# A change to a kernel

A Trainium2 kernel in Tile. Each change is traced through the code before it is run; then its result is given, and at the end why.

## The inputs

From the reference program:

~~~python
D_MODEL = 1024
BATCH = 1
SEQ = 2048
DEPTH = 2
CHUNK = 64
MIX_WIDTH = D_MODEL
ATT_HEADS = 8
ATT_HEAD_DIM = 64
ATT_WIDTH = ATT_HEADS * ATT_HEAD_DIM
LEFT_CHUNKS = 8
BAND = (LEFT_CHUNKS + 1) * CHUNK
REL_CLIP = 256
RET_HEADS = 4
RET_HEAD_DIM = 128
RET_WIDTH = RET_HEADS * RET_HEAD_DIM
SPLIT_WIDTHS = (ATT_WIDTH, ATT_WIDTH, ATT_WIDTH, ATT_WIDTH,
                RET_WIDTH, RET_WIDTH, RET_WIDTH, RET_WIDTH)
IN_WIDTH = sum(SPLIT_WIDTHS)
EPS = 1e-6
ROPE_BASE = 10000.0
NEG_INF = -1e30
kernel_name = "hybrid_chunked_attn_retention"
_drawn_inputs = setup_inputs
def setup_inputs(seed: int = 0) -> dict:
    key = jax.random.key(seed)
    kx, kg, ki, ko, kb, kf = jax.random.split(key, 6)
    x = jax.random.normal(kx, (BATCH, SEQ, D_MODEL), jnp.float32)
    positions = jnp.arange(SEQ, dtype=jnp.int32)
    norm_gain = 1.0 + 0.02 * jax.random.normal(kg, (DEPTH, D_MODEL), jnp.float32)
    w_in = jax.random.normal(ki, (DEPTH, D_MODEL, IN_WIDTH), jnp.float32) * D_MODEL ** -0.5
    w_out = jax.random.normal(ko, (DEPTH, MIX_WIDTH, D_MODEL), jnp.float32) * MIX_WIDTH ** -0.5
    rel_bias = 0.1 * jax.random.normal(kb, (DEPTH, ATT_HEADS, 2 * REL_CLIP + 1), jnp.float32)
    final_gain = 1.0 + 0.02 * jax.random.normal(kf, (D_MODEL,), jnp.float32)
    return {"x": x, "positions": positions, "norm_gain": norm_gain, "w_in": w_in,
            "w_out": w_out, "rel_bias": rel_bias, "final_gain": final_gain}
def setup_inputs(seed=0):
    import zlib
    import numpy as np
    out = dict(_drawn_inputs(seed))
    spreads = {}
    factors = {'rel_bias': 8.0, 'final_gain': 2.703}
    for name, (base, spread) in spreads.items():
        noise = np.random.default_rng([zlib.crc32(name.encode()), seed]).standard_normal(out[name].shape)
        drawn = base * np.exp(spread * noise) if base else spread * noise
        out[name] = __import__('jax').numpy.asarray(drawn.astype(out[name].dtype))
    for name, factor in factors.items():
        out[name] = (out[name] * factor).astype(out[name].dtype)
    return out
~~~

## The kernel

This version passes the check below. Parts that the changes do not touch are left out, as marked.

~~~python
from contextlib import ExitStack
import concourse.bass as bass
import concourse.tile as tile
from concourse import mybir
from concourse.masks import make_identity
from concourse._compat import with_exitstack
F16 = mybir.dt.float16
BF16 = mybir.dt.bfloat16
F32 = mybir.dt.float32
I32 = mybir.dt.int32
AF = mybir.ActivationFunctionType
ALU = mybir.AluOpType
AX = mybir.AxisListType
PSUM = bass.MemoryType.PSUM
DRAM = bass.MemoryType.DRAM
P = 128
EPS = 1e-6
# ... lines 18 to 22 left out
def hybrid_trunk(ctx: ExitStack, tc: tile.TileContext, x, pos, gain, gcol, w_in, w_out, rel, fgain,
                 invf, dmask, dcol, out):
    nc = tc.nc
    SEQ, D = x.shape
    DEPTH = w_in.shape[0]
    KT = D // P
    NT = SEQ // P
    NS = SEQ // 512
    NSW = 4
    act, dve, pool, pe, sp = nc.scalar, nc.vector, nc.gpsimd, nc.tensor, nc.sync
    E = mybir.EngineType
    ctx.enter_context(tc.manual_schedule(engines={E.PE, E.Activation, E.DVE, E.Pool}))
    cp = ctx.enter_context(tc.tile_pool(name="cp", bufs=1))
    b1 = ctx.enter_context(tc.tile_pool(name="b1", bufs=1))
# ... lines 37 to 43 stand in the diff
    psS = ctx.enter_context(tc.tile_pool(name="psS", bufs=1, space=PSUM))
    psR = ctx.enter_context(tc.tile_pool(name="psR", bufs=4, space=PSUM))
    warm = cp.tile([P, 1], F32, tag="warm", name="warm")
    pool.memset(warm, 0.0)
    act.activation(warm, warm, AF.Sin)
    ones = cp.tile([P, 1], BF16, tag="ones", name="ones")
    pool.memset(ones, 1.0)
    ident = cp.tile([P, P], F32, tag="ident", name="ident")
    make_identity(nc, ident)
    mhalf = cp.tile([P, 1], F32, tag="mhalf", name="mhalf")
    pool.memset(mhalf, -0.5)
# ... lines 55 to 60 stand in the diff
    TWO_PI = 6.283185307179586
    P1 = TWO_PI * 4096.0
    PA, PB, PC, PD = 25600.0, 134.0, 1.921875, 84.0 / 16384.0
    PE_ = P1 - PA - PB - PC - PD
    QA = 6.28125
    QB = round((TWO_PI - QA) * 2.0 ** 21) / 2.0 ** 21
# ... lines 67 to 69 left out
    def tables(n, wk):
        ang, k, r, k2 = wk
        pi = k2.bitcast(I32)
# ... lines 73 to 76 left out
        def mulsub(dst, kk, c):
            dve.scalar_tensor_tensor(out=dst, in0=kk, scalar=-c, in1=dst, op0=ALU.mult, op1=ALU.add)
        def rnd(dst, src, mul):
            dve.tensor_scalar(dst, src, mul, MAGIC, op0=ALU.mult, op1=ALU.add)
            dve.tensor_scalar(dst, dst, -MAGIC, None, op0=ALU.add)
# ... lines 82 to 90 left out
        dve.tensor_tensor(k2, k2, ang, op=ALU.add)
# ... lines 92 to 100 left out
        dve.tensor_tensor(k, k, ang, op=ALU.add)
        dve.tensor_scalar(k, k, HALF_PI, PI_CL, op0=ALU.add, op1=ALU.min)
# ... lines 103 to 108 left out
        for hf in range(2):
            sl = slice(hf * 64, hf * 64 + 64)
            cs = slice(hf * 256, hf * 256 + 256)
            sp.dma_start(tab_d[n][0, 0:64, cs], k2[sl, :])
            sp.dma_start(tab_d[n][0, 64:128, cs], k2[sl, :])
            sp.dma_start(tab_d[n][1, 0:64, cs], ang[sl, :])
            sp.dma_start(tab_d[n][1, 64:128, cs], r[sl, :])
        tab_done.add(n)
        yield
    TAB_STEPS = 19
    class St:
        pass
# ... lines 121 to 127 stand in the diff
        if ig is not None:
            dve.tensor_tensor(i.bitcast(F32), i.bitcast(F32), ig, op=ALU.mult)
        return s.bitcast(F32), i.bitcast(F32)
    gains = {}
    def gain_load(l):
        g = gains[l]
        g.b = cp.tile([P, D], F32, tag="gb", name=f"gb{l}")
        sp.dma_start(g.b, gain[l:l + 1, :].to_broadcast([P, D]))
    def gain_scale(l):
        g = gains[l] = St()
        m = b2.tile([P, KT], F32, tag="gsq", name=f"gsq{l}")
        ss = b2.tile([P, 1], F32, tag="gss", name=f"gss{l}")
        gk = gsb[:, l * KT:(l + 1) * KT]
        dve.tensor_tensor_reduce(out=m, in0=gk, in1=gk, scale=1.0, scalar=0.0, op0=ALU.mult, op1=ALU.add, accum_out=ss)
        ss = lowp(ss, f"g{l}")
        yield
        s_, i_ = norm_scale(allsum(ss, f"g{l}", 2.0 ** -60), f"g{l}", None, -1)
        g.i = b2.tile([P, 1], F32, tag="gi", name=f"gi{l}")
        g.m = b2.tile([P, 1], F32, tag="gm", name=f"gm{l}")
        g.e = b2.tile([P, 1], F32, tag="ge", name=f"ge{l}")
        dve.tensor_copy(g.i, i_)
# ... lines 149 to 155 stand in the diff
            act.activation(t_, t_, AF.Copy, scale=b[:, 0:1])
        return t_
    hT = {}
    ring = {}
    def rms(xt, m, e, nm, junk):
        ss = b2.tile([P, 1], F32, tag="ss", name=f"ss{nm}", bufs=4)
        act.activation(junk, xt, AF.Square, accum_out=ss)
        return rms_of(ss, m, e, nm)
    def rms_of(ss, m, e, nm):
        dve.tensor_scalar(ss, ss, m, e, op0=ALU.mult, op1=ALU.add)
        rs = b2.tile([P, 1], F32, tag="rs", name=f"rs{nm}", bufs=4)
        pool.tensor_tensor(rs, ss, mhalf, op=ALU.pow)
        return rs
    def hT_of(l, n):
        if (l, n) not in hT:
            hT[l, n] = (hp.tile([P, KT, 512], F16, tag="hTh", name=f"hTh{l}_{n}"),
                        hp.tile([P, KT, 512], F16, tag="hTl", name=f"hTl{l}_{n}"))
        return hT[l, n]
    def norm(l, t, xt, rows=None):
        n, a = divmod(t, 4)
        hT_of(l, n)
        hh, hl = (h_[:, :, a * P:(a + 1) * P] for h_ in hT[l, n])
        nm = f"n{l}_{t}"
        rs = rms(xt.rearrange("p (k c) -> p k c", c=P), gains[l].m, gains[l].e, nm, hh)
        yield
        dve.scalar_tensor_tensor(out=xt, in0=xt, scalar=rs[:, 0:1], in1=gains[l].b, op0=ALU.mult, op1=ALU.mult)
        yield
        rw = split_rows(xt, nm, rows)
# ... lines 184 to 186 left out
    def split_rows(xt, nm, rows=None, s_=None):
# ... lines 188 to 198 left out
        sp.dma_start_transpose(out=dh, in_=rows[0])
        sp.dma_start_transpose(out=dl, in_=rows[1])
    class Tok:
# ... lines 202 to 212 left out
        def tr(self):
            self.pt = []
            for h in range(2):
                pt = psR.tile([P, KT // 2, P], F32, tag="small", name=f"pt{self.nm}_{h}")
                for kt in range(KT // 2):
                    c = (h * KT // 2 + kt) * P
                    pe.transpose(pt[:, kt, :], self.x[:, c:c + P], ident)
                self.pt.append(pt)
        def hi(self):
            if self.rows:
                self.rw = (b2.tile([P, 1280], F16, tag="sc", name=f"rh{self.nm}")[:, 0:D],
                           b2.tile([P, 1280], F16, tag="pq", name=f"rl{self.nm}")[:, 0:D])
                act.activation(self.rw[0], self.x, AF.Copy)
                return
            for h in range(2):
                act.activation(self.hh[:, h * KT // 2:(h + 1) * KT // 2, :], self.pt[h], AF.Copy)
        def lo(self):
            if self.rows:
                dve.tensor_tensor(self.rw[1], self.x, self.rw[0], op=ALU.subtract)
                return
            for h in range(2):
                ks = slice(h * KT // 2, (h + 1) * KT // 2)
                dve.tensor_tensor(self.hl[:, ks, :], self.pt[h], self.hh[:, ks, :], op=ALU.subtract)
        def dma(self):
            transpose_rows(self.rw, self.hh, self.hl)
    TSEC = (0, 1, 4, 5)
    VSEC = (2, 6, 3, 7)
    def load_sec(src, nm, halves=False):
        v = src.rearrange("(k p) c -> p k c", p=P)
        if not halves:
            st = w4.tile([P, KT, P], F32, tag="w4", name=f"st{nm}")
# ... lines 244 to 250 stand in the diff
    keep = lambda i: i
    def sumsq(sts, nm, dst):
        m1 = b2.tile([P, len(sts)], F32, tag="m1", name=f"m1{nm}", bufs=4)
        for i, (st, k0, k1) in enumerate(sts):
            act.activation(st if dst is None else dst[:, k0:k1, :], st, AF.Square, accum_out=m1[:, i:i + 1])
        if len(sts) == 2:
            dve.tensor_tensor(m1[:, 0:1], m1[:, 0:1], m1[:, 1:2], op=ALU.add)
        return m1[:, 0:1]
    def lowp(m1, nm):
        mb = b2.tile([P, 1], BF16, tag="mb", name=f"mb{nm}", bufs=4)
        dve.tensor_copy(mb, m1)
        return mb
    def allsum(mb, nm, lo=2.0 ** -60, ps=None):
        if ps is None:
            ps = psR.tile([P, 512], F32, tag="small", name=f"ms{nm}")
        pe.matmul(ps[:, 0:1], ones.to_broadcast([P, P]), mb, start=True, stop=True)
        m2 = b2.tile([P, 1], F32, tag="m2", name=f"m2{nm}")
        dve.tensor_scalar(m2, ps[:, 0:1], lo, None, op0=ALU.max)
        return m2
    def convert(sts, dh, dl, s_):
        for (st, k0, k1) in sts:
            act.activation(dh[:, k0:k1, :], st, AF.Copy, scale=s_[:, 0:1])
        yield
        for (st, k0, k1) in sts:
            dve.scalar_tensor_tensor(out=dl[:, k0:k1, :], in0=st, scalar=s_[:, 0:1], in1=dh[:, k0:k1, :],
                                     op0=ALU.mult, op1=ALU.subtract)
        yield
    class Grp:
        tdone = 0
        vdone = 0
    def T_units(g, iv, nm, j):
# ... lines 282 to 297 stand in the diff
            g.h = b3.tile([P, 4, KT, P], F16, tag="wh", name=f"wh{self.nm}")
            g.l = b3.tile([P, 4, KT, P], F16, tag="wl", name=f"wl{self.nm}")
        def load(self, j):
            o = TSEC[j] * 512 + self.s * P
            self.sts.append(load_sec(w_in[self.l, :, o:o + P], f"{self.nm}{j}", self.halves))
        def square(self, j):
            nm = f"{self.nm}{j}"
            self.sq[j] = lowp(sumsq(self.sts[j], nm, self.g.h[:, j]), nm)
        def scale(self, j):
            nm = f"{self.nm}{j}"
            self.sv[j], self.iv[j] = norm_scale(allsum(self.sq[j], nm), nm, gains[self.l].i)
        def split(self, j):
            g, iv, nm = self.g, self.iv, self.nm
            yield from convert(self.sts[j], g.h[:, j], g.l[:, j], self.sv[j])
            g.tdone = j + 1
            T_units(g, iv, nm, j)
    def prep_T(l, s, g, halves=False, w=None):
        w = w or Sections(l, s, g, halves)
        w.load(0)
        yield
        for j in range(4):
            if j < 3:
                w.load(j + 1)
            yield
            w.square(j)
            yield
            yield
            yield
# ... lines 326 to 340 stand in the diff
        g.vh = b3.tile([P, KT, 512], F16, tag="wh", name=f"wh{nm}")
        g.vl = b3.tile([P, KT, 512], F16, tag="wl", name=f"wl{nm}")
        c0 = s * P
        sts = []
        def ld(j):
            o = VSEC[j] * 512 + c0
            sts.append(load_sec(w_in[l, :, o:o + P], f"{nm}{j}"))
        def sq(j):
            return sumsq(sts[j], f"{nm}{j}", g.vh[:, :, j * P:(j + 1) * P])
        def cv(j, s_):
            return convert(sts[j], g.vh[:, :, j * P:(j + 1) * P], g.vl[:, :, j * P:(j + 1) * P], s_)
        def rest(k):
            for _ in range(k):
# ... lines 354 to 357 left out
        iv = [None] * 3
        m1 = [None] * 2
        for j in range(2):
            yield
            m1[j] = lowp(sq(j), f"{nm}{j}")
            yield from rest(3)
            m = allsum(m1[j], f"{nm}{j}")
            sv, iv[j] = norm_scale(m, f"{nm}{j}", gains[l].i)
            yield from cv(j, sv)
            ld(2 + j)
        yield from rest(1)
        m2 = sq(2)
        yield
        yield from rest(1)
        m3 = sq(3)
        dve.tensor_tensor(m2, m2, m3, op=ALU.add)
        m2 = lowp(m2, f"{nm}2")
        yield
        yield from rest(2)
        m = allsum(m2, f"{nm}2")
        sv, iv[2] = norm_scale(m, f"{nm}2", gains[l].i)
        for _ in V_units(l, s, g, iv, nm):
            pass
        yield from cv(2, sv)
        yield from cv(3, sv)
        g.vdone = 4
    def prep_V_next(l, g):
        nm = f"V{l}_0"
# ... lines 386 to 394 stand in the diff
        hi, lo = ([w_[:, :, j * P:(j + 1) * P] for j in range(4)] for w_ in (g.vh, g.vl))
        m = [lowp(sumsq(sts[j], f"{nm}{j}", hi[j]), f"{nm}{j}") for j in range(2)]
        yield
        m2, m3 = (sumsq(sts[j], f"{nm}{j}", hi[j]) for j in (2, 3))
        dve.tensor_tensor(m2, m2, m3, op=ALU.add)
        m.append(lowp(m2, f"{nm}2"))
# ... lines 401 to 412 stand in the diff
        nm = f"O{l}"
        mm = b2.tile([P, 1], F32, tag="omax", name=f"omax{nm}")
        st = load_sec(w_out[l, :, 0:P], f"{nm}m0")
        for j in range(KT):
            yield
            m1 = sumsq(st, f"{nm}m{j}", None)
            if j + 1 < KT:
                st = load_sec(w_out[l, :, (j + 1) * P:(j + 2) * P], f"{nm}m{j + 1}")
            if j == 0:
                dve.tensor_copy(mm, m1)
            else:
                dve.tensor_tensor(mm, mm, m1, op=ALU.add)
        mm = lowp(mm, nm)
        for _ in range(4):
            yield
        m = allsum(mm, nm)
        sv, iv = norm_scale(m, nm)
        go.os = b2.tile([P, 1], F32, tag="o_s", name=f"o_s{l}")
        go.oi = b2.tile([P, 1], F32, tag="o_i", name=f"o_i{l}")
        dve.tensor_copy(go.os, sv)
        dve.tensor_copy(go.oi, iv)
        yield
    def prep_O(l, c, g, go):
        nm = f"O{l}_{c}"
        g.vh = b3.tile([P, KT, 512], F16, tag="wh", name=f"wh{nm}")
        g.vl = b3.tile([P, KT, 512], F16, tag="wl", name=f"wl{nm}")
        sts = [load_sec(w_out[l, :, c * 512:c * 512 + P], f"{nm}0")]
        yield
        for j in range(4):
            if j < 3:
                o = c * 512 + (j + 1) * P
                sts.append(load_sec(w_out[l, :, o:o + P], f"{nm}{j + 1}"))
            yield from convert(sts[j], g.vh[:, :, j * P:(j + 1) * P], g.vl[:, :, j * P:(j + 1) * P], go.os)
    toep = {}
    NH = 4 * 2 * DEPTH
    rel_d = dp.tile([NH, RELW + 1], F32, tag="rel_d", name="rel_d")
    def rel_reverse():
# ... lines 450 to 456 stand in the diff
                           channel_multiplier=1)
        sp.dma_start(rl[0:NH, 0:RELW], rel)
        yield
        ps = psR.tile([P, c8, NH], F32, tag="small", name="rlt")
        for c in range(c8):
            pe.transpose(ps[:, c, :], rl[0:NH, c * P:(c + 1) * P], ident[0:NH, 0:NH])
        dve.tensor_copy(rt, ps)
        yield
        for hf in range(2):
            pr = psR.tile([P, c8 // 2, P], F32, tag="small", name=f"rlr{hf}")
            for c in range(c8 // 2):
                pe.matmul(pr[0:NH, c, :], rt[:, c8 - 1 - hf * c8 // 2 - c, :], anti, start=True, stop=True)
# ... lines 469 to 472 left out
    def bias_scratch(l, s):
        for hh in range(2):
            h = 2 * s + hh
            d = dp.tile([P * RELW], F32, tag=f"toep{h % 4}", name=f"toep{l}_{h}")
# ... lines 477 to 499 left out
    def later(k, fn):
        deferred.append([k, fn])
# ... lines 502 to 510 left out
    def dense_T(l, s, n, g, st):
        hh, hl = hT[l, n]
        nm = f"{l}_{s}_{n}"
        st.tabc = b1.tile([P, 512], F32, tag="tabc", name=f"tabc{nm}")
        st.tabs = b1.tile([P, 512], F32, tag="tabs", name=f"tabs{nm}")
        def tab_load():
            while n not in tab_done:
                pull(1)
            sp.dma_start(st.tabc, tab_d[n][0])
            sp.dma_start(st.tabs, tab_d[n][1])
        def evacuate(j, ps):
            if j == 0:
                st.q = b2.tile([P, 2, 2, 512], F16, tag="q", name=f"q{nm}")
                qq = b1.tile([P, 2, 512], F16, tag="qq", name=f"qq{nm}")
                act.activation(qq[:, 0, :], ps, AF.Copy, scale=2.0 ** -16)
                dve.scalar_tensor_tensor(out=qq[:, 1, :], in0=ps, scalar=2.0 ** -16, in1=qq[:, 0, :], op0=ALU.mult,
                                         op1=ALU.subtract)
# ... lines 528 to 530 left out
            elif j == 1:
                st.k = b3.tile([P, 2, 512], F16, tag="k", name=f"k{nm}")
                kk = b1.tile([P, 2, 512], F16, tag="swp", name=f"kk{nm}")
                kh, kl = kk[:, 0, :], kk[:, 1, :]
                act.activation(kh, ps, AF.Copy, scale=2.0 ** -16)
                dve.scalar_tensor_tensor(out=kl, in0=ps, scalar=2.0 ** -16, in1=kh, op0=ALU.mult, op1=ALU.subtract)
                sp.dma_start(st.k[0:64, 0, :], kh[0:64, :])
                sp.dma_start(st.k[64:128, 1, :], kh[64:128, :])
# ... lines 539 to 556 stand in the diff
                    if first:
                        later(1, tab_load)
                else:
                    st.rk = rot
                    later(5 if first else 2, swap)
        first = (l, s, n) == (0, 0, 0)
        if first:
            ps = [psD.tile([P, 512], F32, tag="dense", name=f"dT{nm}_{j}") for j in range(2)]
            for (j, a) in ((0, 0), (0, 1), (0, 2), (1, 0), (1, 1), (1, 2), (0, 3), (1, 3)):
                cs = slice(a * P, (a + 1) * P)
                m = 0
                for (w_, h_) in ((g.h, hh), (g.h, hl), (g.l, hh)):
                    for kt in range(KT):
                        pe.matmul(ps[j][:, cs], w_[:, j, kt, :], h_[:, kt, cs], start=(m == 0), stop=(m == 23))
                        m += 1
                yield
            for j in range(2):
                evacuate(j, ps[j])
                yield
        for j in range(2 if first else 0, 4):
            if j == 2 and not first:
                tab_load()
            if first:
                ps = psR.tile([P, 512], F32, tag="small", name=f"dT{nm}_{j}")
            else:
                ps = psD.tile([P, 512], F32, tag="dense", name=f"dT{nm}_{j}")
# ... lines 583 to 585 left out
            for kt in range(KT):
                for (w_, h_) in ((g.h, hh), (g.h, hl), (g.l, hh)):
                    pe.matmul(ps, w_[:, j, kt, :], h_[:, kt, :], start=(m == 0), stop=(m == 23))
                    m += 1
                    if m in (8, 16) or (m == 24 and first):
                        yield
            evacuate(j, ps)
            yield
    def dense_V(l, s, n, g, st):
        hh, hl = hT[l, n]
        nm = f"{l}_{s}_{n}"
        st.v = b3.tile([P, 4, 2, 129], F16, tag="v", name=f"v{nm}")
        pool.memset(st.v[:, :, :, 64:65], 1.0)
        st.rv, st.g = [], []
        while g.vdone < 4:
            pull(1)
        for a in range(4):
            ps = psD.tile([P, 512], F32, tag="dense", name=f"dV{nm}_{a}")
            m = 0
            for kt in range(KT):
                for (w_, h_) in ((g.vh, hh), (g.vl, hh), (g.vh, hl)):
                    pe.matmul(ps, h_[:, kt, a * P:(a + 1) * P], w_[:, kt, :], start=(m == 0), stop=(m == 23))
# ... lines 608 to 623 stand in the diff
    def attention(l, s, n, g, st, prev):
        units = []
        for a in range(4):
            for hx in range(2):
                units.append((a, hx))
        ya = {}
        def qk(a, hx):
            u = St()
            u.a, u.hx = a, hx
            u.nm = f"{l}_{s}_{n}_{a}_{hx}"
# ... lines 634 to 636 left out
            S = psS.tile([P, 1024], F32, tag="S", name=f"S{u.nm}")
            cs = slice(a * P, (a + 1) * P)
            cuts = sorted({0, nb} | {j for j in range(nb) if u.kts[j] == (st, 0) or j == 4})
            for j0, j1 in zip(cuts, cuts[1:]):
# ... lines 641 to 643 left out
                pe.matmul(o, st.q[:, hx, 0, cs], k_, start=True, stop=False)
                pe.matmul(o, st.q[:, hx, 1, cs], k_, start=False, stop=True)
            v = b2.tile([P, 640], F32, tag="sc", name=f"sc{u.nm}")[:, 0:w]
            m = b2.tile([P, 1], F32, tag="mq", name=f"mq{u.nm}")
            dve.tensor_tensor_reduce(out=v, in0=S[:, 0:w], in1=g.bias[hx][:, 640 - w:640], scale=1.0, scalar=-3.0e38,
                                     op0=ALU.add, op1=ALU.max, accum_out=m)
            dve.tensor_scalar(m, m, g.nc[:, 0:1], LN_PSC, op0=ALU.mult, op1=ALU.add)
            act.activation(v, v, AF.Exp, bias=m[:, 0:1], scale=g.c[:, 0:1])
            pq = b2.tile([P, 1280], F16, tag="pq", name=f"pq{u.nm}")
            act.activation(pq[:, 0:w], v, AF.Copy)
# ... lines 654 to 657 left out
        def pv(u):
            t = 4 * n + u.a
            o = psR.tile([P, 512], F32, tag="small", name=f"o{u.nm}")
            for b, (q_, a_) in enumerate(u.kts):
# ... lines 662 to 665 left out
            def out_():
                rl = b2.tile([P, 1], F32, tag="rl", name=f"rl{u.nm}")
                dve.reciprocal(rl, o[:, 64:65])
# ... lines 669 to 677 left out
            later(1, out_)
        ret = retention(l, s, n, g, st)
        for i, (a, hx) in enumerate(units):
            flow(1)
            u = qk(a, hx)
            yield
            if i % 2 == 0:
                next(ret, None)
            yield
            if i % 2 == 1:
# ... lines 688 to 693 stand in the diff
            nm = f"{l}_{s}_{t}"
# ... lines 695 to 721 stand in the diff
            pool.tensor_tensor(ss, ss, mhalf, op=ALU.pow)
            def fin(t=t, a=a, r2=r2, ss=ss, nm=nm):
                y = b1.tile([P, P], F32, tag="yr", name=f"yr{nm}")
                dve.scalar_tensor_tensor(out=y, in0=r2[:, 0:P], scalar=ss[:, 0:1], in1=st.g[a][:, P:256],
                                         op0=ALU.mult, op1=ALU.mult)
                sp.dma_start(y_d[t][:, 512 + s * P:512 + (s + 1) * P], y)
            later(2, fin)
            yield
    def y_load(l, t):
        u = St()
        u.nm = f"y{l}_{t}"
        u.t = t
        if t < 8:
            u.y = w4.tile([P, D], F32, tag="w4", name=f"yy{u.nm}")
        else:
            u.y = b2.tile([P, D], F32, tag="q", name=f"yy{u.nm}")
        sp.dma_start(u.y, y_d[t])
        return u
    def x_load(l, u):
        if l + 1 == DEPTH or u.t < 12:
            f = (hT[l, 0] if l + 1 == DEPTH else hT_of(l + 1, NS - 1))[u.t // 2 % 2].rearrange("p k c -> p (k c)").bitcast(F32)
            u.x = f[:, u.t % 2 * D:(u.t % 2 + 1) * D]
        else:
            u.x = w4.tile([P, D], F32, tag="w4", name=f"xx{u.nm}")
        sp.dma_start(u.x, x[u.t * P:(u.t + 1) * P, :] if l == 0 else x_d[u.t])
    def y_scale(l, u, go):
        m = b2.tile([P, 1], F32, tag="ym", name=f"ym{u.nm}")
        u.rows = (b2.tile([P, 1280], F16, tag="sc", name=f"rh{u.nm}")[:, 0:D],
                  b2.tile([P, 1280], F16, tag="pq", name=f"rl{u.nm}")[:, 0:D])
# ... lines 751 to 757 left out
    def y_turn(u):
        if u.t + 1 == NT:
            u.h, u.lo = (b2.tile([P, 10, P], F16, tag="pT", name=f"y{c}{u.nm}")[:, 0:KT, :] for c in "hl")
        else:
            u.h = b1.tile([P, KT, P], F16, tag=("qq", "tabc")[u.t % 2], name=f"yh{u.nm}")
            u.lo = b1.tile([P, KT, P], F16, tag=("swp", "tabs")[u.t % 2], name=f"yl{u.nm}")
# ... lines 764 to 766 left out
            return rms(xt, 1.0 / D, EPS, f"f{t}", psS.tile([P, D], F32, tag="S", name=f"fj{t}"))
# ... lines 768 to 773 left out
    def residual(l, t, xt, at, rows, on_pe):
        hh, hl = (h_[:, :, t % 4 * P:(t % 4 + 1) * P] for h_ in hT_of(l, t // 4))
        nm = f"n{l}_{t}"
# ... lines 777 to 780 left out
            u.x = xt if on_pe or rows else psS.tile([P, D], F32, tag="S", name=f"xn{nm}")
            dve.scalar_tensor_tensor(out=u.x, in0=xt, scalar=u.rs[:, 0:1], in1=gains[l].b, op0=ALU.mult, op1=ALU.mult)
        def turn():
            u.p = psS.tile([P, KT, P], F32, tag="S", name=f"pt{nm}")
            for kt in range(KT):
                pe.transpose(u.p[:, kt, :], xt[:, kt * P:(kt + 1) * P], ident)
        def halves():
# ... lines 788 to 800 left out
    def final_half(t, xt, c):
        lo, hi = xt[:, 0:512], xt[:, 512:1024]
        junk = psS.tile([P, D], F32, tag="S", name=f"fj{t}_{c}")
# ... lines 804 to 815 left out
        act.activation(lo, lo, AF.Copy, scale=rs[:, 0:1])
# ... lines 817 to 831 left out
    def wout(l, go, gc, us, wT=None):
        end = l + 1 == DEPTH
        halves = [(t, c) for t in range(NT) for c in range(2)]
# ... lines 835 to 837 left out
        for r in range(6 * NT):
# ... lines 839 to 855 left out
            if i % 3 == 0:
                ps = psD.tile([P, 512], F32, tag="dense", name=f"dO{l}_{t}_{c}")
            for m in range(8 * (i % 3), 8 * (i % 3) + 8):
                kt, w = divmod(m, 3)
                h_, w_ = ((u.h, gc[c].vh), (u.h, gc[c].vl), (u.lo, gc[c].vh))[w]
# ... lines 861 to 876 left out
        push((fn() for fn in rest), len(rest))
# ... lines 878 to 880 left out
    def push(gen, steps):
        bg.append([gen, steps])
    def pull(k):
        for _ in range(k):
# ... lines 885 to 891 left out
    def drain(gen):
        for _ in gen:
# ... lines 894 to 899 left out
    def run(gen, att, thirds):
        left = thirds
        for _ in gen:
            tick()
            if att[0] is not None and next(att[0], att) is att:
                att[0] = None
            ring["att_done"] = att[0] is None
            todo = sum(max(b[1], 0) for b in bg)
            if todo == 0 and bg:
                todo = 1
# ... lines 910 to 916 stand in the diff
                next(nx[t - 3])
            yield
            if t - 2 in nx:
                next(nx[t - 2])
            if t - 3 in nx:
                next(nx[t - 3])
            yield
            if t - 1 in xt:
                nx[t - 1] = norm(0, t - 1, xt[t - 1])
# ... lines 926 to 932 stand in the diff
    xb = b3.tile([P, 2, D], F32, tag="wl", name="xb")
    xs0 = [xa[:, 0, :], xa[:, 1, :], xb[:, 0, :], xb[:, 1, :]]
    states = {}
    st0 = states[0, 0, 0] = St()
    g00 = grp(0, 0)
# ... lines 938 to 944 left out
    class Scales:
        used = 0
        def __init__(self, nm, w):
            self.nm, self.w = nm, w
            self.m = b2.tile([P, 2], F32, tag="qm", name=f"m1{nm}", bufs=5)[:, 0:w]
        def sq(self, k, src, dst):
            act.activation(dst, src, AF.Square, accum_out=self.m[:, k:k + 1])
# ... lines 952 to 954 left out
        def sc(self):
            nm, w = self.nm, self.w
            c = Scales.used = Scales.used + 2
            ps = ms0[:, c:c + w]
            pe.matmul(ps, ones.to_broadcast([P, P]), self.mb, start=True, stop=True)
            if w == 2 and nm == "V2":
                ps_, w = b2.tile([P, 1], F32, tag="m2", name=f"m2s{nm}"), 1
                dve.tensor_reduce(ps_, ps, axis=AX.X, op=ALU.add)
                ps = ps_
            m2, e, s_, i_ = (b2.tile([P, 2], (F32, I32, I32, I32)[i], tag=f"q{i}", name=f"sc{i}{nm}",
                                     bufs=(2, 1, 4, 5)[i])[:, 0:w] for i in range(4))
            dve.tensor_scalar(m2, ps, 2.0 ** -60, None, op0=ALU.max)
            dve.tensor_scalar(e, m2.bitcast(I32), 24, 23, op0=ALU.logical_shift_right, op1=ALU.logical_shift_left)
            dve.tensor_scalar(s_, e, -1.0, float(204 << 23), op0=ALU.mult, op1=ALU.add)
            dve.tensor_scalar(i_, e, float(50 << 23), None, op0=ALU.add)
            dve.tensor_scalar(i_.bitcast(F32), i_.bitcast(F32), gains[0].i[:, 0:1], None, op0=ALU.mult)
            self.s = [s_.bitcast(F32)[:, k:k + 1] for k in range(w)]
            self.i = [i_.bitcast(F32)[:, k:k + 1] for k in range(w)]
    far = [hT_of(0, n) for n in (0, NS - 1, NS - 2)][1:]
    late = [h_.rearrange("p k c -> p (k c)").bitcast(F32)[:, i * D:(i + 1) * D] for f in far for h_ in f for i in range(2)]
    vst = [late[4 + j].rearrange("p (k c) -> p k c", c=P) for j in range(4)]
    x_in(0)
    W = Sections(0, 0, g00, False)
    sp.dma_start(gsb, gcol)
    gains[0] = St()
    gain_load(0)
    sp.dma_start(invf_sb, invf)
    t0 = tables(0, [gp.tile([P, 256], F32, tag="gt", name=f"wk{i}") for i in range(4)])
    go_on(t0)
    W.load(0)
    for t in range(1, 4):
        x_in(t)
    W.load(1)
# ... lines 988 to 994 stand in the diff
        sp.dma_start(vst[j], w_in[0, :, o:o + P].rearrange("(k p) c -> p k c", p=P))
    for t in range(4, 8):
        sp.dma_start(late[t - 4], x[t * P:(t + 1) * P, :])
    gb0 = gains[0].b
    gs = gain_scale(0)
    go_on(gs, gs)
    gains[0].b = gb0
    ms0 = psS.tile([P, D], F32, tag="S", name="ms0")
    xk = [Tok(t, xs0[t] if t < 4 else late[t - 4], t >= 4) for t in range(8)]
    d0 = dense_T(0, 0, 0, g00, st0)
    g00.vh = b3.tile([P, KT, 512], F16, tag="wh", name="whV0_0")
    g00.vl = b3.tile([P, KT, 512], F16, tag="wl", name="wlV0_0")
# ... lines 1007 to 1009 left out
    of = {"W0": ("W0", 0), "W1": ("W1", 0), "W2": ("W2", 0), "W3": ("W2", 1),
          "V0": ("V0", 0), "V1": ("V0", 1), "V2": ("V2", 0), "V3": ("V2", 1)}
    def parts(n):
        j = int(n[1])
        if n[0] == "W":
            return W.sts[j][0][0], g00.h[:, j], g00.l[:, j]
# ... lines 1016 to 1019 left out
    def sec_sq(n):
        scs[of[n][0]].sq(of[n][1], parts(n)[0], parts(n)[1])
    def sec_hi(n):
        act.activation(parts(n)[1], parts(n)[0], AF.Copy, scale=scale_of(n))
    def sec_lo(n):
        dve.scalar_tensor_tensor(out=parts(n)[2], in0=parts(n)[0], scalar=scale_of(n), in1=parts(n)[1],
# ... lines 1026 to 1031 stand in the diff
    def V_un():
        if not vu:
            vu.append(V_units(0, 0, g00, scs["V0"].i + scs["V2"].i, "V0_0"))
        next(vu[0])
    t1 = tables(1, [xs0[1][:, i * 256:(i + 1) * 256] for i in range(4)])
    steps = {"d": lambda: go_on(d0), "t": lambda: go_on(t0), "u": lambda: go_on(t1), "r": lambda: go_on(rl_),
             "Tu": T_un, "Vu": V_un, "bs": lambda: go_on(bs0), "bt": lambda: go_on(bt0)}
    for t in range(8):
        for f in ("sq", "rs", "mul", "tr", "hi", "lo", "dma"):
            steps[f"x{f}{t}"] = getattr(xk[t], f)
    for n in of:
        for f, fn in (("sq", sec_sq), ("hi", sec_hi), ("lo", sec_lo)):
# ... lines 1044 to 1047 left out
        for nm in names.split():
# ... lines 1049 to 1058 left out
    push(rounds(["xhi4 xrs5", "xlo4 xmul5", "xdma4 xhi5 xrs6 bt", "xlo5 xmul6", "xdma5 xhi6 xrs7", "xlo6 xmul7 u",
                 "xdma6 xhi7", "xlo7 u", "xdma7 u u bt", "u u bt", "u u", "u u bt"]), 12)
    att = [None]
    for l in range(DEPTH):
        gO = [Grp(), Grp()]
        go = Grp()
        for s in range(NSW):
            g = grp(l, s)
            for n in range(NS):
                first = (l, s, n) == (0, 0, 0)
                if not first:
                    st = St()
                    states[l, s, n] = st
                    dT = dense_T(l, s, n, g, st)
                else:
                    st = st0
                if n == 0 and not first:
                    bs, bt = bias_scratch(l, s), bias_tiles(l, s, g)
                    later(1, lambda bs=bs: next(bs))
                    for k in (4, 8, 17, 21):
                        later(k, lambda bt=bt: next(bt))
# ... lines 1080 to 1086 stand in the diff
                        gr = gain_scale(l_)
                        later(2, lambda gr=gr: next(gr))
                        later(10, lambda gr=gr: next(gr))
                if n == (NS - 1 if (l, s) == (0, 0) else 1):
                    if s + 1 < NSW:
                        push(prep_T(l, s + 1, grp(l, s + 1)), 25)
                    else:
                        push(prep_O(l, 0, gO[0], go), 9)
                if n == NS - 1 and s == 1 and l + 1 < DEPTH:
                    gain_load(l + 1)
                if not first:
                    run(dT, att, 10 if n == 0 else 14 if (l, s, n) == (0, 0, NS - 1) else 22 if (l, s) == (0, 0) else 24)
                if n == NS - 1 and s == NSW - 1:
                    us = []
                    push(wout_first(l, go, us), 10)
                if n == 0 and s == 2:
                    push(prep_Omax(l, go), 13)
                if n == NS - 1:
                    if s + 1 < NSW:
                        push(prep_V(l, s + 1, grp(l, s + 1)), 23)
                    else:
                        push(prep_O(l, 1, gO[1], go), 9)
                run(dense_V(l, s, n, g, st), att, 24 if n == NS - 1 and s < NSW - 1 else 12)
                if first:
# ... lines 1111 to 1115 left out
        if l + 1 == DEPTH:
            ring["fg"] = b3.tile([P, D], F32, tag="wh", name="fg")
# ... lines 1118 to 1171 left out
def kernel(**inputs):
# ... lines 1173 to 1179 left out
    for name, a in arrays_of(inputs).items():
        arrays[f"in_{name}_dram"] = a
        args.append(nc.dram_tensor(f"in_{name}_dram", a.shape, _mybir.dt.from_np(a.dtype), kind="ExternalInput").ap())
    shape = arrays["in_x_dram"].shape
    args.append(nc.dram_tensor("out_0_dram", shape, _mybir.dt.from_np(_np.dtype("float32")), kind="ExternalOutput").ap())
# ... lines 1185 to 1188 left out
~~~

## The check

Each version is built for the chip and then run in the instruction-level simulator with its race detector on. The run must end, and the outputs must be finite and agree with the reference within bounds. A version can fail by a data race, a semaphore race, a deadlock, NaN or inf, wrong values, a read of memory that it has not written, or a refusal by the build. The simulator fills memory that was never written with NaN and refuses most reads of bytes that still belong to an earlier tile. Tile gives a tile its slot at its first write; tiles of one tag take their slots in the order in which the code first writes them, while other ready work may be reordered; a deadlock over slots is found when the kernel is built.

## Change 1, to the kernel above

~~~diff
--- before.py
+++ after.py
@@ -37,7 +37,7 @@
     b2 = ctx.enter_context(tc.tile_pool(name="b2", bufs=2))
     b3 = ctx.enter_context(tc.tile_pool(name="b3", bufs=3))
     hp = ctx.enter_context(tc.tile_pool(name="hp", bufs=NS))
-    w4 = ctx.enter_context(tc.tile_pool(name="w4", bufs=4))
+    w4 = ctx.enter_context(tc.tile_pool(name="w4", bufs=3))
     gp = ctx.enter_context(tc.tile_pool(name="gp", bufs=5))
     dp = ctx.enter_context(tc.tile_pool(name="dp", bufs=1, space=DRAM))
     psD = ctx.enter_context(tc.tile_pool(name="psD", bufs=2, space=PSUM))
@@ -55,6 +55,7 @@
     invf_sb = cp.tile([P, 1], F32, tag="invf", name="invf_sb")
     gsb = cp.tile([P, DEPTH * KT], F32, tag="gsb", name="gsb")
     dcs = cp.tile([P, 12], F32, tag="dcs", name="dcs")
+    rdc = cp.tile([P, 4], F32, tag="rdc", name="rdc")
     y_d = [dp.tile([P, D], F32, tag=f"y_d{t}", name=f"y_d{t}") for t in range(NT)]
     x_d = [dp.tile([P, D], F32, tag=f"x_d{t}", name=f"x_d{t}") for t in range(NT)]
     tab_d = [dp.tile([2, P, 512], F32, tag=f"tab{n}", name=f"tab{n}") for n in range(NS)]
@@ -121,7 +122,7 @@
     def norm_scale(sq, nm, ig=None, k=14):
         e = b2.tile([P, 1], I32, tag="p2e", name=f"e{nm}")
         s = b2.tile([P, 1], I32, tag="p2s", name=f"s{nm}", bufs=8)
-        i = b2.tile([P, 1], I32, tag="p2i", name=f"i{nm}", bufs=24)
+        i = b2.tile([P, 1], I32, tag="p2i", name=f"i{nm}", bufs=12)
         dve.tensor_scalar(e, sq.bitcast(I32), 24, 23, op0=ALU.logical_shift_right, op1=ALU.logical_shift_left)
         dve.tensor_scalar(s, e, -1.0, float((190 + k) << 23), op0=ALU.mult, op1=ALU.add)
         dve.tensor_scalar(i, e, float((64 - k) << 23), None, op0=ALU.add)
@@ -149,7 +150,7 @@
         dve.scalar_tensor_tensor(out=g.m, in0=g.i, scalar=2.0 ** -20 / D, in1=g.i, op0=ALU.mult, op1=ALU.mult)
         dve.scalar_tensor_tensor(out=g.e, in0=g.i, scalar=2.0 ** -20 * EPS, in1=g.i, op0=ALU.mult, op1=ALU.mult)
         yield
-    def mul_cols(tag, a, b, c, nm, bufs=4):
+    def mul_cols(tag, a, b, c, nm, bufs=3):
         t_ = b2.tile([P, 1], F32, tag=tag, name=f"{tag}{nm}", bufs=bufs)
         act.activation(t_, a, AF.Copy, scale=c)
         if b is not None:
@@ -244,7 +245,8 @@
             sp.dma_start(st, v)
             return [(st, 0, KT)]
         h = KT // 2
-        st = [b2.tile([P, h, P], F32, tag=("rot2", "rot3")[i], name=f"st{nm}_{i}") for i in range(2)]
+        st = [b2.tile([P, 3 - i, 512], F16, tag=("rot2", "rot3")[i], name=f"st{nm}_{i}") for i in range(2)]
+        st = [t_[:, 0:2].rearrange("p a c -> p (a c)").bitcast(F32).rearrange("p (k c) -> p k c", c=P) for t_ in st]
         for i in range(2):
             sp.dma_start(st[i], v[:, i * h:(i + 1) * h, :])
         return [(st[i], i * h, (i + 1) * h) for i in range(2)]
@@ -282,16 +284,16 @@
         if j == 1:
             g.c = mul_cols("c", iv[0], iv[1], 2.0 ** 9, nm)
             g.nc = mul_cols("nc", g.c, None, -1.0, nm)
-            g.ci = b2.tile([P, 1], F32, tag="ci", name=f"ci{nm}", bufs=4)
+            g.ci = b2.tile([P, 1], F32, tag="ci", name=f"ci{nm}", bufs=3)
             dve.reciprocal(g.ci, g.c)
-        if j == 2:
-            g.urq = mul_cols("urq", iv[2], None, 2.0 ** -10, nm)
         if j == 3:
-            g.urk = mul_cols("urk", iv[3], None, 2.0 ** -10, nm)
+            g.qk = mul_cols("qk", iv[2], iv[3], 1.0, nm)
+            dve.tensor_scalar(g.msk, g.msk, g.rd, None, op0=ALU.mult)
     class Sections:
         def __init__(self, l, s, g, halves=False):
             g.msk = b2.tile([P, P], F32, tag="msk", name=f"msk{l}_{s}")
             sp.dma_start(g.msk, dmask[:, s, :])
+            g.rd = rdc[:, s:s + 1]
             self.l, self.s, self.g, self.halves = l, s, g, halves
             self.nm = f"T{l}_{s}"
             self.sts, self.sq, self.iv, self.sv = [], [None] * 4, [None] * 4, [None] * 4
@@ -326,15 +328,19 @@
             w.scale(j)
             yield from w.split(j)
     def V_units(l, s, g, iv, nm):
-        g.urv = mul_cols("urv", iv[1], None, 2.0 ** -10, nm)
+        g.urv = mul_cols("urv", dcs[:, s:s + 1], None, 2.0 ** (-13 - s), nm)
         g.ugh = mul_cols("ugh", iv[2], None, 2.0 ** -11, nm)
         g.ka = mul_cols("ka", iv[0], iv[2], 2.0 ** -5, nm)
         gk = mul_cols("gqk", iv[2], dcs[:, 4 + s:5 + s], 2.0 ** -11, nm)
-        yield
-        dve.tensor_tensor(gk, gk, gk, op=ALU.mult)
-        dve.reciprocal(gk, gk)
+        g.re = mul_cols("re", iv[1], g.qk, 2.0 ** (32 + s), nm)
+        act.activation(g.re, g.re, AF.Copy, scale=gk[:, 0:1])
+        yield
+        for u in (gk, g.re):
+            dve.tensor_tensor(u, u, u, op=ALU.mult)
+            dve.reciprocal(u, u)
+        dve.tensor_scalar(g.re, g.re, EPS, 2.0 ** -120, op0=ALU.mult, op1=ALU.max)
+        dve.tensor_scalar(g.re, g.re, 2.0 ** 120, None, op0=ALU.min)
         g.ra = mul_cols("ra", gk, dcs[:, 8 + s:9 + s], 1.0, nm)
-        g.re = mul_cols("re", gk, None, EPS, nm)
         yield
     def prep_V(l, s, g):
         nm = f"V{l}_{s}"
@@ -386,9 +392,10 @@
         src = [w_in[l, :, VSEC[j] * 512:VSEC[j] * 512 + P] for j in range(4)]
         sts = [load_sec(src[j], f"{nm}{j}", True) for j in range(2)]
         yield
-        st = b2.tile([P, KT, P], F32, tag="q", name=f"st{nm}2")
-        sp.dma_start(st, src[2].rearrange("(k p) c -> p k c", p=P))
-        sts += [[(st, 0, KT)], load_sec(src[3], f"{nm}3")]
+        for j in (2, 3):
+            st = b2.tile([P, KT, P], F32, tag="q", name=f"st{nm}{j}")
+            sp.dma_start(st, src[j].rearrange("(k p) c -> p k c", p=P))
+            sts.append([(st, 0, KT)])
         yield
         g.vh = b3.tile([P, KT, 512], F16, tag="wh", name=f"wh{nm}")
         g.vl = b3.tile([P, KT, 512], F16, tag="wl", name=f"wl{nm}")
@@ -401,12 +408,10 @@
         yield
         yield
         iv = [None] * 3
-        for j in range(2):
+        for j in (2, 0, 1):
             sv, iv[j] = norm_scale(allsum(m[j], f"{nm}{j}"), f"{nm}{j}", gains[l].i)
-            yield from convert(sts[j], hi[j], lo[j], sv)
-        sv, iv[2] = norm_scale(allsum(m[2], f"{nm}2"), f"{nm}2", gains[l].i)
-        yield from convert(sts[2], hi[2], lo[2], sv)
-        yield from convert(sts[3], hi[3], lo[3], sv)
+            for i in ((2, 3) if j == 2 else (j,)):
+                yield from convert(sts[i], hi[i], lo[i], sv)
         yield from V_units(l, 0, g, iv, nm)
         g.vdone = 4
     def prep_Omax(l, go):
@@ -450,7 +455,7 @@
         c8 = (RELW + 1) // P
         rl = b2.tile([P, D], F32, tag="q", name="rl")
         rt = b1.tile([P, c8, NH], F32, tag="dT", name="rt")
-        anti = b1.tile([P, P], F32, tag="ktok", name="anti")
+        anti = b1.tile([P, KT, P], F16, tag="ktok", name="anti").rearrange("p k c -> p (k c)").bitcast(F32)[:, 0:P]
         pool.memset(rl[0:NH, 0:RELW + 1], 0.0)
         pool.memset(anti, 0.0)
         pool.affine_select(out=anti, in_=anti, compare_op=ALU.not_equal, fill=1.0, base=1 - P, pattern=[[1, P]],
@@ -539,18 +544,31 @@
                 sp.dma_start(st.k[64:128, 0, :], kl[0:64, :])
                 sp.dma_start(st.k[0:64, 1, :], kl[64:128, :])
             else:
-                u = g.urq if j == 2 else g.urk
-                rot = b2.tile([P, 512], F32, tag=f"rot{j}", name=f"rot{nm}_{j}")
-                act.activation(rot, ps, AF.Copy, scale=u[:, 0:1])
-                def swap(rot=rot, j=j):
+                w = 5 - j
+                rot = b2.tile([P, w, 512], F16, tag=f"rot{j}", name=f"rot{nm}_{j}")
+                raw = rot[:, 0:2].rearrange("p a c -> p (a c)").bitcast(F32)
+                act.activation(raw, ps, AF.Copy, scale=2.0 ** (-16 if j == 2 else -22))
+                def swap(rot=rot, raw=raw, j=j):
                     swp = b1.tile([P, 512], F32, tag="swp", name=f"swp{nm}_{j}")
-                    sp.dma_start(swp[0:64, :], rot[64:128, :])
-                    sp.dma_start(swp[64:128, :], rot[0:64, :])
+                    sp.dma_start(swp[0:64, :], raw[64:128, :])
+                    sp.dma_start(swp[64:128, :], raw[0:64, :])
                     def turn():
-                        pool.tensor_tensor(rot, rot, st.tabc, op=ALU.mult)
+                        pool.tensor_tensor(raw, raw, st.tabc, op=ALU.mult)
                         pool.tensor_tensor(swp, swp, st.tabs, op=ALU.mult)
-                        pool.tensor_tensor(rot, rot, swp, op=ALU.add)
-                    later(4 if j == 2 and first else 3, turn)
+                        pool.tensor_tensor(swp, raw, swp, op=ALU.add)
+                    def halve():
+                        act.activation(rot[:, 0], swp, AF.Copy)
+                        dve.tensor_tensor(rot[:, 1], swp, rot[:, 0], op=ALU.subtract)
+                        if j == 2:
+                            act.activation(rot[:, 2], rot[:, 0], AF.Copy, scale=2.0 ** -11)
+                    def tokens():
+                        st.kt = b1.tile([P, KT, P], F16, tag="ktok", name=f"kt{nm}")
+                        sp.dma_start_transpose(out=st.kt, in_=rot.rearrange("p a c -> p (a c)"))
+                    d = 4 if j == 2 and first else 3
+                    later(d, turn)
+                    later(d + 1, halve)
+                    if j == 3:
+                        later(5 if first else 11, tokens)
                 if j == 2:
                     st.rq = rot
                     swap()
@@ -608,16 +626,19 @@
                     m += 1
                     if m in (8, 16):
                         yield
-            rv = gp.tile([P, P], F32, tag="rv", name=f"rv{nm}_{a}")
+            rv = gp.tile([P, 3, P], F16, tag="rv", name=f"rv{nm}_{a}")
             gt = gp.tile([P, 256], F32, tag="gt", name=f"gt{nm}_{a}")
             pv_ = ps[:, 0:P].rearrange("p (h d) -> p h d", h=2)
             vh_ = st.v[:, a, :, 0:64]
             act.activation(vh_, pv_, AF.Copy, scale=2.0 ** -16)
             act.activation(gt, ps[:, 256:512], AF.Tanh, scale=g.ugh[:, 0:1])
-            act.activation(rv, ps[:, P:256], AF.Copy, scale=g.urv[:, 0:1])
+            act.activation(rv[:, 0], ps[:, P:256], AF.Copy, scale=g.urv[:, 0:1])
             dve.scalar_tensor_tensor(out=st.v[:, a, :, 65:129], in0=pv_, scalar=2.0 ** -16, in1=vh_,
                                      op0=ALU.mult, op1=ALU.subtract)
+            dve.scalar_tensor_tensor(out=rv[:, 1], in0=ps[:, P:256], scalar=g.urv[:, 0:1], in1=rv[:, 0],
+                                     op0=ALU.mult, op1=ALU.subtract)
             dve.scalar_tensor_tensor(out=gt, in0=gt, scalar=1.0, in1=ps[:, 256:512], op0=ALU.add, op1=ALU.mult)
+            act.activation(rv[:, 2], rv[:, 0], AF.Copy, scale=2.0 ** -11)
             st.rv.append(rv)
             st.g.append(gt)
             yield
@@ -688,6 +709,12 @@
                 next(ret, None)
             pipe.append(lambda u=u: pv(u))
             yield
+    def products(out_, pairs):
+        for i, (w_, m_) in enumerate(pairs):
+            pe.matmul(out_, w_, m_, start=(i == 0), stop=(i + 1 == len(pairs)))
+    def apart(dst, src):
+        act.activation(dst[:, 0], src, AF.Copy, scale=2.0 ** -11)
+        dve.scalar_tensor_tensor(out=dst[:, 1], in0=dst[:, 0], scalar=-2.0 ** 11, in1=src, op0=ALU.mult, op1=ALU.add)
     def retention(l, s, n, g, st):
         for a in range(4):
             t = 4 * n + a
@@ -695,27 +722,30 @@
             cs = slice(a * P, (a + 1) * P)
             last = t == NT - 1
             r1 = psR.tile([P, 512], F32, tag="small", name=f"r1{nm}")
-            pe.matmul(r1[:, 0:P], st.rk[:, cs], st.rq[:, cs], start=True, stop=True)
-            dT = b1.tile([P, P], F32, tag="dT", name=f"dT{nm}")
+            products(r1[:, 0:P], [(st.rk[:, i, cs], st.rq[:, j, cs]) for i, j in ((0, 0), (0, 1), (1, 0))])
+            dT = b1.tile([P, 2, P], F16, tag="dT", name=f"dT{nm}")
+            dve.tensor_tensor(r1[:, P:2 * P], r1[:, 0:P], g.msk, op=ALU.mult)
+            apart(dT, r1[:, P:2 * P])
+            yield
+            r2 = psR.tile([P, 512], F32, tag="small", name=f"r2{nm}")
+            rv = st.rv[a]
+            terms = [(dT[:, 0], rv[:, 0]), (dT[:, 0], rv[:, 1]), (dT[:, 1], rv[:, 2])]
+            if t > 0:
+                sh = ring["halves"]
+                terms += [(st.rq[:, 0, cs], sh[:, 0]), (st.rq[:, 1, cs], sh[:, 0]), (st.rq[:, 2, cs], sh[:, 1])]
+            products(r2[:, 0:P], terms)
             if not last:
-                pe.transpose(r1[:, P:2 * P], st.rk[:, cs], ident)
-                kt_ = b1.tile([P, P], F32, tag="ktok", name=f"ktok{nm}")
-                act.activation(kt_, r1[:, P:2 * P], AF.Copy, scale=dcs[:, s:s + 1])
-            dve.tensor_tensor(dT, r1[:, 0:P], g.msk, op=ALU.mult)
-            yield
-            r2 = psR.tile([P, 512], F32, tag="small", name=f"r2{nm}")
-            pe.matmul(r2[:, 0:P], dT, st.rv[a], start=True, stop=(t == 0))
-            if t > 0:
-                pe.matmul(r2[:, 0:P], st.rq[:, cs], ring["state"], start=False, stop=True)
-            if not last:
-                pe.matmul(r2[:, P:2 * P], kt_, st.rv[a], start=True, stop=True)
-                ns = b2.tile([P, P], F32, tag="state", name=f"state{nm}")
+                kh, kl = st.kt[:, a, :], st.kt[:, 4 + a, :]
+                products(r2[:, P:2 * P], [(kh, rv[:, 0]), (kh, rv[:, 1]), (kl, rv[:, 0])])
+                ns = b2.tile([P, P], F32, tag="state", name=f"state{nm}", bufs=1)
                 if t > 0:
                     dve.scalar_tensor_tensor(out=ns, in0=ring["state"], scalar=(1.0 - 2.0 ** (-5 - s)) ** P,
                                              in1=r2[:, P:2 * P], op0=ALU.mult, op1=ALU.add)
                 else:
                     dve.tensor_copy(ns, r2[:, P:2 * P])
                 ring["state"] = ns
+                ring["halves"] = b1.tile([P, 2, P], F16, tag="sh", name=f"sh{nm}")
+                apart(ring["halves"], ns)
             ss = b2.tile([P, 1], F32, tag="rss", name=f"rss{nm}")
             act.activation(r2[:, 2 * P:3 * P], r2[:, 0:P], AF.Square, accum_out=ss)
             dve.tensor_scalar(ss, ss, g.ra[:, 0:1], g.re[:, 0:1], op0=ALU.mult, op1=ALU.add)
@@ -910,7 +940,7 @@
             if bg:
                 pull(min(-(-todo // max(left, 1)), todo))
             left -= 1
-    def norms_from_input(ts):
+    def norms_from_input(ts, spaces=None):
         nx, xt = {}, {}
         for t in range(ts[0], ts[-1] + 4):
             if t - 3 in nx:
@@ -926,7 +956,7 @@
                 next(nx[t - 1])
             for t_ in ((t, t + 1) if t == ts[0] else (t + 1,)):
                 if t_ in ts:
-                    xt[t_] = w4.tile([P, D], F32, tag="w4", name=f"xin{t_}")
+                    xt[t_] = spaces[t_ - ts[0]] if spaces else w4.tile([P, D], F32, tag="w4", name=f"xin{t_}")
                     sp.dma_start(xt[t_], x[t_ * P:(t_ + 1) * P, :])
             yield
     xa = b3.tile([P, 2, D], F32, tag="wh", name="xa")
@@ -988,7 +1018,9 @@
     rl_ = rel_reverse()
     go_on(rl_)
     W.load(2)
-    W.load(3)
+    w3 = hT_of(0, 1)[0].rearrange("p k c -> p (k c)").bitcast(F32)[:, 0:D].rearrange("p (k c) -> p k c", c=P)
+    sp.dma_start(w3, w_in[0, :, TSEC[3] * 512:TSEC[3] * 512 + P].rearrange("(k p) c -> p k c", p=P))
+    W.sts.append([(w3, 0, KT)])
     sp.dma_start(dcs, dcol)
     for j in range(4):
         o = VSEC[j] * 512
@@ -1026,6 +1058,7 @@
                                  op0=ALU.mult, op1=ALU.subtract)
     g00.tdone = 4
     def T_un():
+        dve.reciprocal(rdc, dcs[:, 0:4])
         for j in (2, 3, 1):
             T_units(g00, [scs["W0"].i[0], scs["W1"].i[0]] + scs["W2"].i, "T0_0", j)
     vu = []
@@ -1080,7 +1113,7 @@
                 if (l, s) == (0, 0) and 0 < n < NS - 1:
                     if n == 1:
                         push(t1, TAB_STEPS - 10)
-                    push(norms_from_input(range(4 * n + 4, 4 * n + 8)), 21)
+                    push(norms_from_input(range(4 * n + 4, 4 * n + 8), late[0:4] if n == 1 else None), 21)
                     push(tables(n + 1, [xs0[n + 1][:, i * 256:(i + 1) * 256] for i in range(4)]), TAB_STEPS)
                 if (l, s, n) == (0, 1, 1):
                     for l_ in range(1, DEPTH):
~~~

### Trace

1. Hunks in order.
- `w4` 4→3 slots; new `rdc` [128,4]; `p2i` 24→12; `mul_cols` and `ci` 4→3.
- `load_sec` halves: `rot2`/`rot3` become F16 [P,3,512]/[P,2,512], viewed as F32.
- `T_units`: `urq`, `urk` removed; `g.qk` added; `g.msk` multiplied by `g.rd = rdc[:, s:s+1]`.
- `V_units`: new `urv`, `re` formulas.
- `prep_V_next`: section 3 moves to tag `q`; order (2,0,1).
- `anti`: tag `ktok` becomes [P,8,128] F16.
- `evacuate`: F16 hi/lo `rot`, `halve`, `tokens` (DMA transpose into `st.kt`, tag `ktok`).
- `dense_V`: `rv` F16 [P,3,128].
- `retention`: `products`, `apart`, `dT` [P,2,128] F16, new tag `sh`, tag `state` with `bufs=1`.
- `norms_from_input(spaces)`, `w3` inside `hT_of(0,1)[0]`, reciprocal in `T_un`, `late[0:4]` for tokens 8..11.

2. Views. Do the new views fit? `t_[:, 0:2]` is 1024 F16 = 2048 B = 512 F32 = [4,128], and `h = KT // 2 = 4`. `raw` is likewise 512 F32. `w = 5 - j` gives 3 for `rot2` and 2 for `rot3`, equal to `3 - i` in `load_sec`. `anti` takes 128 of the 512 F32 that 1024 F16 hold. All shapes agree.

3. `rdc`. Is it written before its first read? `T_un` issues `dve.reciprocal(rdc, dcs[:, 0:4])` ahead of its loop over j = 2, 3, 1. The read `dve.tensor_scalar(g.msk, g.msk, g.rd, ...)` comes at j == 3 on the same engine. `sp.dma_start(dcs, dcol)` stands in the prologue before the steps run. Later groups call `T_units` from `split`, after the prologue. `g.qk` is set at j == 3 and read in `V_units`; for `g00` the order of "Tu" and "Vu" is in left-out lines.

4. `halve` and `tokens`. `turn` reads `raw` twice and ends with `pool.tensor_tensor(swp, raw, swp, op=ALU.add)`. Only then does `halve` overwrite `rot[:, 0]` and `rot[:, 1]` from `swp`, so no live byte of `raw` is lost. `tokens` is queued at 11 (first: 5), `halve` at d+1 = 4, so the transpose reads finished halves. Its source is [128,1024] F16, a 2-byte type with 128 partitions, issued from SP into SBUF. Block `a` is hi and block `4 + a` is lo, as `kh, kl` index them. The `swp` slot is now held until `halve`; when the next `swp` tile is written depends on the left-out tick code.

5. Retention operands. Are they legal? All `products` operands are F16 in SBUF, with F32 output in PSUM. `dve.tensor_tensor(r1[:, P:2 * P], r1[:, 0:P], g.msk, ...)` has one PSUM input and a 4-byte PSUM write. In `apart(dT, ...)` the DVE instruction has `in0=dst[:, 0]` in SBUF and `in1=src` in PSUM, again one PSUM input. In `r2` the first group closes before the `start=True` of `r2[:, P:2 * P]`. The Trainium skill's page "PSUM — Partial Sum Buffer" states that such a matmul clears written-bits over the bank and leaves the data, so `r2[:, 0:P]` stays readable.

6. Split arithmetic. `apart` gives hi = src·2^-11 and lo = src − 2^11·hi. The terms hi·rv0 + hi·rv1 + lo·rv2, with rv2 = rv0·2^-11, sum to src·rv·2^-11. The state terms rq0·sh0 + rq1·sh0 + rq2·sh1 carry the same 2^-11. The factor `dcs[:, s]` now sits in `rv` through `urv`, and `msk` is multiplied by its reciprocal per partition, the key token, so the two cancel in the intra-chunk product and the factor stays in the state product. The exponents of `norm_scale` at k = 14 could be checked against `2.0 ** (32 + s)`, but `dcol` is built in left-out lines.

7. Tag `state`. The line is now `ns = b2.tile([P, P], F32, tag="state", name=f"state{nm}", bufs=1)`, where the pool `b2` gave 2 slots before. Does one slot carry the recurrence?
- t = 0 (l=0, s=0, n=0, a=0): `last` is false. `dve.tensor_copy(ns, r2[:, P:2 * P])` is the first write, so `state0_0_0` takes slot 0. Then `ring["state"] = ns`, and `apart(ring["halves"], ns)` reads it.
- t = 1: `last` is false and t > 0. `dve.scalar_tensor_tensor(out=ns, in0=ring["state"], ..., in1=r2[:, P:2 * P], ...)` is the first write of the new tile for t = 1. `ring["state"]` is still the tile of t = 0, since the assignment follows the instruction.
- A tile gets its slot at its first write, so this instruction needs a free `state` slot. The only slot belongs to the tile of t = 0, which is released after all its accessors. This same instruction is its last reader.
- The instruction therefore waits on a release that waits on the instruction. With 2 slots, t = 1 took slot 1 while reading slot 0, and t = 2 took slot 0 once the tile of t = 0 was free.
- t = 7 meets the same pattern against the tile of t = 6; t = 14 is the last such write, and t = 15 is `last` and writes no state.
- Does any line make this an in-place update? Each trip calls `b2.tile` under a new name, and `ns` is never set to `ring["state"]`. No printed line breaks the cycle, and it does not depend on the schedule.

8. Tag `sh` in `b1`, 1 slot. Does it have the same fault? At t = 1 the matmuls of `products(r2[:, 0:P], terms)` read the old `ring["halves"]`. The new tile is first written later by the ACT copy in `apart`, which reads `ns` and not the old halves. The release precedes that write, so one slot serves. `dT` behaves alike: its readers at trip t are written before the next `apart(dT, ...)`.

9. `w4` at 3. The prologue loads sections 0, 1, 2 into three slots, and section 3 goes to `w3`. In `prep_V`, `ld(2 + j)` follows `cv(j, sv)` in the code, so section 2 can wait for the slot of section 0; the live count reaches 2 or 3. In `wout`, `y_load` for t < 8 and, outside the last layer, `x_load` for t ≥ 12 use `w4`, and their depth is in left-out lines. `prep_V_next` holds two `q` tiles in 2 slots and converts them first.

10. Borrowed spaces. `w3` lies in the hi tile of `hT[0,1]`, which tokens 4..7 overwrite; the order against "Wlo3" is in left-out lines. `late[0:4]` lies in `hT[0,3]`: `far[0]` is n = 3, first filled by the norms pushed at n == 2, after tokens 8..11 were pushed at n == 1. The `p2i`, `ci` and `mul_cols` counts only shrink to 12 and 3, with one tile of each `mul_cols` tag per group.

11. Weighing. Step 7 finds a slot cycle on tag `state` at t = 1 of the first retention, certain on every schedule and resting on printed lines. Other slot shortages (`w4`, `swp`, `ktok`) are only possible and would end in the same way. SBUF space cannot be totalled here; `w4` frees 4 KiB against growth in `rot2`, `ktok`, `rv` and `sh`. Numeric questions arise only in a run, which a cycle found at build time prevents. The forecast is a deadlock over the single `state` slot, reported when the kernel is built.

Verdict before the run: it deadlocks (chance of passing: 14 in 100).

### Result

The version deadlocked.

~~~text
DeadlockException: Deadlock detected!
Tile msk0_2_4065 (needed by I-4066, InstDMACopy from kernel.py::295) is waiting for a slot of tag 'msk' of pool 'b2' (bufs=2); all of that tag's slots are held by msk0_0_153, msk0_1_2479.
Tile gb1_5449 (needed by I-5450, InstDMACopy from kernel.py::136) is waiting for a slot of tag 'gb' of pool 'cp' (bufs=1); all of that tag's slots are held by gb0_158.
Tile hTh1_3_11622 (needed by I-11624, InstDMACopy from kernel.py::776) is waiting for a slot of tag 'hTh' of pool 'hp' (bufs=4); all of that tag's slots are held by hTh0_0_146, hTh0_1_185, hTh0_2_150, hTh0_3_148.
Tile xin15_1800 (needed by I-1801, InstDMACopy from kernel.py::960) is waiting for a slot of tag 'w4' of pool 'w4' (bufs=3); all of that tag's slots are held by xin12_1717, xin13_1719, xin14_1742.
Tile hTl1_3_11623 (needed by I-12228, InstDMACopy from kernel.py::776) is waiting for a slot of tag 'hTl' of pool 'hp' (bufs=4); all of that tag's slots are held by hTl0_0_147, hTl0_1_186, hTl0_2_151, hTl0_3_149.
Tile S0_0_0_2_1_1409 (needed by I-1410, InstMatmult from kernel.py::665) is waiting for a slot of tag 'S' of pool 'psS' (bufs=1); all of that tag's slots are held by S0_0_0_2_0_1328.
Tile state0_0_1_1292 (needed by I-1293, InstTensorScalarPtr from kernel.py::742) is waiting for a slot of tag 'state' of pool 'b2' (bufs=1); all of that tag's slots are held by state0_0_0_1115.
If the tiles on a line above must be live at the same time, raise bufs= for their tag or give some of them another tag.
  line 1218, in kernel: with _tile.TileContext(nc) as tc:
~~~

## Trying a fix

Step 7 found this fault: `state0_0_1_1292` waits for the one slot held by `state0_0_0_1115`, and I-1293, the `scalar_tensor_tensor`, is both its first writer and the old tile's last reader. A repair must update one tile in place, which keeps the single slot that the change wanted.

~~~diff
--- before.py
+++ after.py
@@ -738,5 +738,7 @@
                 kh, kl = st.kt[:, a, :], st.kt[:, 4 + a, :]
                 products(r2[:, P:2 * P], [(kh, rv[:, 0]), (kh, rv[:, 1]), (kl, rv[:, 0])])
-                ns = b2.tile([P, P], F32, tag="state", name=f"state{nm}", bufs=1)
+                if t == 0:
+                    ring["state"] = b2.tile([P, P], F32, tag="state", name=f"state{nm}", bufs=1)
+                ns = ring["state"]
                 if t > 0:
                     dve.scalar_tensor_tensor(out=ns, in0=ring["state"], scalar=(1.0 - 2.0 ** (-5 - s)) ** P,
~~~

For t > 0 the instruction now reads and writes the same tile element by element, so it needs no second slot; `apart` reads it before the next update. A new tile comes only at t = 0, after the last use of the old one. No space is added. The remaining risk is a second shortage, of `w4` at 3 slots, `swp` or `ktok`, or an error in the new scale factors that the deadlock hid; the other waits in the message look like followers. Chance of passing: 85 in 100.

The patched version passed the check.

The run confirms the cause: with one tile updated in place, the check passes, and the other waits vanish with the fault. "A repair must update one tile in place" is too strong: a second slot would also break the cycle. The patch cures the fault and keeps the single slot. It gives up no overlap that the printed lines show, since the DVE instruction in `apart` already waits for the ACT copy. The patched version was not run on a chip.

## Why change 1 failed

The deciding rule is Tile's: a tile takes its slot at its first write, and the slot comes free only after the last use of the tile that holds it. Before the change the 2 default slots of pool `b2` protected these lines, because successive state tiles alternated between them.

On a chip. The build stops while the instructions are being ordered, so no program exists and nothing reaches a chip.

The trace in hindsight. Step 7 decided it, naming the tag and the trip t = 1.

Step 10 is false in "first filled by the norms pushed at n == 2": the prologue's `sp.dma_start(late[t - 4], ...)` writes `late[0:4]` first, with tokens 4..7.

Steps 3, 4, 6, 9 and 10 left points to left-out lines. The patched version differs from the failing one only in the `state` lines, and it passed. So for this check `w4` at 3, `swp`, `ktok`, the borrowed spaces, SBUF space and the scale exponents hold. Step 9 did not count the `xin` tiles of `w4`, which the message lists; that wait did not stop the patched version.

To carry over. When a tag is cut to one slot, check whether any use of the previous tile is the first write of the new tile itself or has to wait for that write. Such an overlap needs a second slot, or code that ends the overlap, such as an in-place update of a single tile.
